# A change to a kernel

A Trainium2 kernel in raw Bass. Each change is traced through the code before it is run; then its result is given, and at the end why.

## The inputs

From the reference program:

~~~python
D_MODEL = 1024
BATCH = 1
SEQ = 256
DEPTH = 2
GRID_W = 64
CTX_LEN = 256
HEAD_DIM = 64
NA_HEADS = 8
NA_WIN_H = 8
NA_WIN_W = 16
GQA_Q_HEADS = 8
GQA_KV_HEADS = 2
GQA_REP = GQA_Q_HEADS // GQA_KV_HEADS
NA_WIDTH = NA_HEADS * HEAD_DIM
GQA_Q_WIDTH = GQA_Q_HEADS * HEAD_DIM
GQA_KV_WIDTH = GQA_KV_HEADS * HEAD_DIM
IN_SIZES = (NA_WIDTH, NA_WIDTH, NA_WIDTH, GQA_Q_WIDTH, GQA_KV_WIDTH, GQA_KV_WIDTH, D_MODEL, D_MODEL)
IN_COLS = sum(IN_SIZES)
IN_SPLITS = tuple(int(v) for v in np.cumsum(IN_SIZES)[:-1])
D_FF = -(-(8 * D_MODEL) // (3 * 256)) * 256
Q_BLOCK = 128
ROPE_THETA = 10000.0
EPS = 1e-6
SCALE = HEAD_DIM ** -0.5
CHUNK = 64
N_HEADS_FOX = 6
N_HEADS_SB = 5
N_HEADS_DSA = 5
W_FOX = N_HEADS_FOX * HEAD_DIM
W_SB = N_HEADS_SB * HEAD_DIM
W_DSA = N_HEADS_DSA * HEAD_DIM
KV_LATENT = 128
N_IDX_HEADS = 4
IDX_DIM = 64
TOPK_MAX = 256
ROPE_THETA_2 = 500000.0
ROPE_DIM = HEAD_DIM // 4
D_FF_2 = 2816
N_BRANCH = 3
_drawn_inputs = setup_inputs
def setup_inputs(seed=0):
    out = dict(first_inputs(seed))
    for name, value in second_inputs(seed + 1).items():
        if name != "x":
            out[name + "_2"] = value
    return out
def setup_inputs(seed=0):
    import zlib
    import numpy as np
    out = dict(_drawn_inputs(seed))
    spreads = {}
    factors = {'norm1': 4.241,
     'na_rpb': 4.119,
     'q_gain': 8.0,
     'k_gain': 7.967,
     'g_ffn1_2': 3.015,
     'g_kv_latent_2': 7.344,
     'g_idx_k_2': 4.015,
     'g_ffn2_2': 4.574,
     'g_final_2': 2.772}
    for name, (base, spread) in spreads.items():
        noise = np.random.default_rng([zlib.crc32(name.encode()), seed]).standard_normal(out[name].shape)
        drawn = base * np.exp(spread * noise) if base else spread * noise
        out[name] = __import__('jax').numpy.asarray(drawn.astype(out[name].dtype))
    for name, factor in factors.items():
        out[name] = (out[name] * factor).astype(out[name].dtype)
    return out
~~~

## The kernel

This version passes the check below. Parts that the changes do not touch are left out, as marked.

~~~python
import itertools
from contextlib import ExitStack
import concourse.bass as bass
import numpy as np
from concourse import mybir
F32 = mybir.dt.float32
F32R = mybir.dt.float32r
ALU = mybir.AluOpType
ACT = mybir.ActivationFunctionType
AX_X = mybir.AxisListType.X
P = 128
S = 256
# ... lines 13 to 27 left out
RING = 4
SLOT = 2048
# ... lines 30 to 32 left out
T_BANKS = (5, 6)
# ... lines 34 to 111 left out
class Piece:
    def __init__(self, n, s, src, length):
        self.n, self.s, self.length = n, s, length
        self.srcs = src if isinstance(src, list) else [(0, length, src)]
        self.slot, self.landed = n % RING, 0
# ... lines 117 to 120 left out
class Plan:
    def __init__(self):
        self.items, self.pieces, self.splits = [], [], []
# ... lines 124 to 128 left out
    def fill(self, bank, takers=1):
        f = Fill(bank, self.taken[bank], self.full[bank] + 1, self.taken[bank] + takers)
        self.full[bank], self.taken[bank] = f.full, f.taken
        return f
    def unread(self, bank, *n):
        return dict(bank=bank, room=self.taken[bank], n=n)
    def linear(self):
        self.lin += 1
        if (self.lin - 1) % LIN == self.held:
            self.lin += 1
        return self.fill((self.lin - 1) % LIN)
    def piece(self, src, length, split=True):
        p = Piece(len(self.pieces), len(self.splits) if split else None, src, length)
        self.in_slot[p.slot] += 16 * len(p.srcs)
        p.landed = self.in_slot[p.slot]
        self.pieces.append(p)
        if split:
            self.splits.append(p)
        return p
# ... lines 148 to 150 left out
    def look_ahead(self):
        done = 0
        for p in self.pieces:
# ... lines 154 to 160 left out
def hybrid_kernel(nc, xt, vec_d, con_d, tables_d, rpb, w, out):
    with ExitStack() as ctx:
# ... lines 163 to 166 left out
        def sem(name):
            return ctx.enter_context(nc.semaphore(name))
# ... lines 169 to 174 left out
        ring = [sb(f"ring{i}", SLOT) for i in range(RING)]
        w_hi = [sb(f"w_hi{i}", SLOT, F32R) for i in range(2)]
# ... lines 177 to 196 left out
        ring_lo = [over(f"ring_lo{i}", SLOT, r_at + 4 * SLOT * i) for i in range(RING)]
# ... lines 198 to 216 left out
        hroot2, turned_by2, relu_t = arena[:, 12428:12684], arena[:, 12684:13196], arena[:, 13196:13708]
        mg2_hi, mg2_lo = over("mg2_hi", KC * S, b_at), over("mg2_lo", KC * S, b_at + 4 * KC * S)
        gate_lo = over("gates_b", KC * S, h_at + 4 * KC * S, F32)
        gate_hi = over("gates_c", KC * S, l_at + 4 * KC * S, F32)
        def gates2(g):
            src, at = ((X, KC), (gate_lo, 0), (gate_hi, 0))[g // 8]
            return src[:, (at + g % 8) * S:(at + g % 8 + 1) * S]
        def gates1(l, g):
            if l == 0:
                src, at = (bias_t, g - 12) if g >= 12 else (arena, g if g < 8 else g + 6)
                return src[:, at * SQ:(at + 1) * SQ]
            if g < KC:
                return X[:, (KC + g) * S:(KC + g + 1) * S]
            at = (g - KC) * SQ + S + (2048 if g >= 12 else 0)
            return arena[:, at:at + S]
        first_mod_in = [arena[:, i * SLOT:(i + 1) * SLOT] for i in range(4)] + [bias_t[:, 0:SLOT], bias_t[:, SLOT:2 * SLOT], tables[:, 0:SLOT], prob_t]
        def normed(st, c):
            return y1[:, c * SQ:(c + 1) * SQ] if st["ahead"] else tmp[c % 4]
        def y1_hi(c, T):
            return (ya_hi if c < 4 else yb_hi)[:, c % 4 * SQ:c % 4 * SQ + T]
        def xs(c, s):
            return X[:, (s * KC + c) * S:(s * KC + c + 1) * S]
        def xt_of(c, T):
            return X[:, :].rearrange("p (s c t) -> p c s t", s=2, c=KC)[:, c, 0:T // S, :]
        def by_s(a, T):
            return a[:, 0:T].rearrange("p (s t) -> p s t", t=S)
        def low_of(d):
            c = d["c"]
            return h_hi[:, c * SQ + S:(c + 1) * SQ] if d["wide"] else at_T(h_lo, c, S)
        def high_of(d):
            c = d["c"]
            return h_hi[:, c * SQ:c * SQ + S] if d["wide"] else at_T(h_hi, c, S)
        def at_T(a, c, T, o=0, n=None):
            return a[:, c * T + o:c * T + o + (T if n is None else n)]
        def plain(a):
            return a.bitcast(F32)
        def v(name, at=0, n=1):
            return vec[:, VEC[name] + at:VEC[name] + at + n]
        def cn(name, a=0, b=None):
            block, o, n = CON[name]
            return (tables if block else con)[:, o + a:o + (n if b is None else b)]
        ident = cn("ident")
        s_tables, s_vec, s_con, s_x, s_rpb, s_kvup, s_out = (sem(n) for n in (
            "tables_landed", "vec_landed", "con_landed", "x_landed", "rpb_landed", "kvup_landed", "out_stored"))
        landed = [sem(f"slot{i}_landed") for i in range(RING)]
        mod_landed, mod_used = [sem(f"mod_piece{i}_landed") for i in range(2)], sem("mod_piece_used")
        first_landed, s_spread = [sem(f"first_mod{i}_landed") for i in range(8)], sem("spread_landed")
        summed_sel_ready, first_added, first_lo_in = sem("summed_sel_ready"), sem("first_squares_added"), sem("first_rows_in")
        mod_acc, mod_sums = sem("mod_products_added"), sem("mod_rows_summed")
        psum_full = [sem(f"psum{i}_full") for i in range(8)]
        psum_taken = [sem(f"psum{i}_taken") for i in range(8)]
        piece_begun, w_hi_ready, w_lo_ready = sem("piece_begun"), sem("w_hi_ready"), sem("w_lo_ready")
        setup, silu_c_ready, amp_ready = sem("setup"), sem("silu_c_ready"), sem("amp_ready")
        x_done, squares, sq_added, rstd_ready = (sem(n) for n in ("x_done", "squares", "squares_added", "rstd_ready"))
        h_hi_ready, h_lo_ready, norm_y, norm_full = (sem(n) for n in ("h_hi_ready", "h_lo_ready", "norm_y", "norm_full"))
        half_out, gate_in, hid_in = sem("half_copied"), sem("gate_scaled"), sem("hidden_in")
        silu_done, hid_hi_ready, hid_ready = sem("silu_done"), sem("hidden_hi_ready"), sem("hidden_ready")
        two_in, two_out, gains_ready = sem("two_norms_in"), sem("two_norms_out"), sem("gains_ready")
        hsquares, hrecips, rope_ready = sem("hsquares"), sem("hrecips"), sem("rope_ready")
        na_bias_ready, sel_ready, key_twice = sem("na_bias_ready"), sem("selection_ready"), sem("index_key_twice")
        keys_swapped, odd_lo_ready = sem("keys_swapped"), sem("odd_h_lo_ready")
        exp_r, recip_r, probs_r = sem("exp_ready"), sem("recip_ready"), sem("probs_ready")
        f_x, f_ln, f_ls = sem("forget_logits"), sem("forget_ln"), sem("log_sigmoid_ready")
        relu_r, relu_used = sem("relu_ready"), sem("relu_used")
        z_abs, z_exp, z_ln, z_sp, z_a = (sem(n) for n in (
            "sb_abs_ready", "sb_exp_ready", "sb_ln_ready", "sb_softplus_ready", "sb_a_ready"))
        sig_r, mg_part, mg_full, mg_hi_ready, mg_ready = (sem(n) for n in (
            "sigmoid_ready", "merged_part", "merged_full", "merged_hi_ready", "merged_ready"))
        y_hi_ready, y_ready, pad_ready = sem("y_hi_ready"), sem("y_ready"), sem("pad_ready")
        out_ready = sem("out_ready")
        dve_chain, act_chain = sem("dve_chain"), sem("act_chain")
        plan = Plan()
        add, fill, linear, piece, count = plan.add, plan.fill, plan.linear, plan.piece, plan.count
        feats, last_u, kv_last, units, own, loaded = {}, [None], [None], {}, [], []
        def mod_src(l, j, c):
            return w["mod"][l].rearrange("(u k) p n -> k p u n", k=2)[c // 4][:, 4 * j:4 * j + 4, c % 4 * 512:(c % 4 + 1) * 512]
        def first_src(half, v_, k):
            return w["mod"][0].rearrange("(u k) p n -> k p u n", k=2)[k][:, 2 * v_ + half, :].rearrange("p (u n) -> p u n", u=4)
        def mod_unit(l, j, aside=False, f=None, f2=None):
            f = f or fill(MOD_BANK)
            for c in range(KC):
                m = add("mod", l=l, j=j, c=c, f=f)
                if aside:
                    m.update(p=None, used=count("mod_used", 1 if c < KC - 1 else 0), **loaded[len(own)])
                    own.append(m)
                else:
                    m.update(p=piece(mod_src(l, j, c), SLOT, False))
                yield m
            add("mod_turn", l=l, j=j, of=f, f=f2 or linear())
        def mod_half(l, j, c):
            n, h, k = 4 * j + c // 4 * 2, c % 4 // 2, c % 2 * 2 * 512
            return w["mod"][l].rearrange("(n h) p m -> h p n m", h=2)[h][:, n:n + 2, k:k + 1024]
        def mod_rows(l, units):
            to_sum, to_turn, summed_by = [], [], {}
            def behind():
                for total in to_sum:
                    add("mod_sum", **total)
                turns = [add("mod_turn", l=l, j=t["j"], of=t["f"], f=fill(TURN_BANK)) for t in to_turn]
                to_turn[:] = [t for t in to_sum if t["half"]]
                to_sum.clear()
                return turns
            for j, vecs in units:
                f = fill(MOD_BANK)
                for c in range(KC):
# ... lines 321 to 325 left out
                    if c % 4 == 3:
                        total = dict(j=j, half=half, vecs=vecs, f=f, acc=m["acc"], sums=None if half else count("mod_sums"))
                        to_sum.append(total)
                        for slot in (0, 1) if vecs == 2 else (half,):
                            summed_by[slot] = total
# ... lines 331 to 333 left out
        def mod_loads(l, js, bufs, after=None, src=mod_src):
            for i in range(KC * len(js)):
                k = len(loaded)
                loaded.append(dict(buf=bufs[k % 2], slot=k % 2, landed=16 * (k // 2 + 1)))
# ... lines 338 to 348 left out
        def sums(T, two=False):
            direct = dict(alone=turns_of[0] % 2, sq=plan.counts["squares"]) if last_alone[0] else {}
            return dict(T=T, two=two, added=plan.counts["sq_added"], f=fill(V_BANK), n=count("norm"), **direct)
        def spread(T, two=False):
            return dict(f2=fill(T_BANKS[0]), g=fill(T_BANKS[1]) if two else None)
        def half_norm(l, which, s, stride=SQ):
            n = dict(l=l, which=which, s=s, stride=stride, f2=fill(T_BANKS[s]), g=None, base=plan.counts["h"], y=plan.counts.get("norm_y", 0),
# ... lines 356 to 370 left out
        def by_stream(tiles, terms, g, src, l, which, among, x_left=KC + 2):
            def tile(p, c, m, s, **kw):
                return add("resid", pieces=[p], tiles=[(c, linear())], T=S, s=s, how="mod", parts=[[(0, at, k) for at, k in terms(m)]],
                           g=g, xd=[None], halves=None, nxt=[prep(c, S, "stats", s=s)], src=src, **kw)
            last = tiles[-1][0]
            for i, (p, c, m) in enumerate(tiles):
# ... lines 377 to 379 left out
            for (p, c, m), (mids, first, behind) in zip(tiles, among):
# ... lines 381 to 403 left out
        def full_norm(T, l, which, ahead=False):
# ... lines 405 to 429 left out
        def feat(name, src, chunks, T, length=SLOT, fresh=None, norm=None, l=0):
            p = piece(src, length)
            together = fresh is not None and not norm
            both = [linear() for _ in chunks] if together else []
            for i, c in enumerate(chunks):
                f = both[i] if together else linear()
# ... lines 436 to 438 left out
                add("feat", name=name, p=p, c=c, i=i, n=len(chunks), T=T, f=f, fresh=fresh if i == 0 else None, norm=norm, l=l,
                    tiles=[f] if not together else [] if i else both, stride=S if name[0] == "2" else SQ)
                yield c
        def run_all(*tiles):
            for t in tiles:
                for _ in t:
                    pass
        def tok(name, src, n, length, cols, T, dst, scaled=False, n_out=None):
            ps_ = [piece(src[k], length) for k in range(n)]
            fs = [linear() if n == 1 else fill(3 + t) for t in range(T // P)]
            feats[name, 0] = fs[-1]
            add("tok", pieces=ps_, cols=cols, T=T, dst=dst, fs=fs, scaled=scaled, n=n_out or cols)
        def gate_up(src, i, T, fresh=None, norm=None, scaled=False, wide=False):
            p = piece(src, SLOT)
            a = linear()
            if norm:
                norm.update(sums(**norm["of"]))
            u = linear()
            if norm:
                norm.update(spread(**norm["of"]))
            add("gate_up", p=p, i=i, T=T, a=a, u=u, fresh=fresh, norm=norm, n=count("hid"), late=i > 0, scaled=count("gate_in") if scaled else None,
                wide=wide, silu=count("silu") if wide else None, halves=count("halves", 2) if wide else None, prev=last_u[0])
            last_u[0] = u
        last_prep = [None]
        def resid(srcs, tiles, T, how, parts, g=None, nxt=None):
            pieces, tiles = [piece(s, n) for s, n in srcs], [(c, linear()) for c in tiles]
            wide = how in ("half", "mod_wide")
            xd = [count("x_done") if wide else None for _ in tiles]
            halves = count("halves") if wide else None
            nxt = [prep(c, T, *nxt) if nxt else None for c, _ in tiles]
            add("resid", pieces=pieces, tiles=tiles, T=T, how=how, parts=parts, g=g, xd=xd, halves=halves, nxt=nxt,
                last=last_prep[0] if wide and tiles[0][0] else None)
            last_prep[0] = nxt[-1]
        def attention(pairs, behind=False):
            steps = []
            for p in pairs:
                p["steps"] = []
                for t in range(2):
                    a = count("step") - 1
                    p["steps"].append(dict(p=p, t=t, a=a, nk=P if p["causal"] and t == 0 else p["nk"],
                                           exp=count("exp", p["heads"]), first=p if t == 0 else {}))
                steps += p["steps"]
            return dict(steps=steps, i=0, split=[], behind=behind)
        def y_splits(split):
            for c, args in split:
                add("y_split", args=args, n=count("y"), after=c["V"], pad=c.get("pad"))
        def att(g, n=1, inside=False):
            for _ in range(n):
                steps, i = g["steps"], g["i"]
                if i >= len(steps) + 4:
                    return
                split, g["split"] = g["split"], []
                if not g["behind"]:
                    y_splits(split)
                g["i"] += 1
                if i < len(steps):
                    steps[i]["S"] = [fill(S_BANKS[h]) for h in range(steps[i]["p"]["heads"])]
                if 3 <= i < len(steps) + 3 and steps[i - 3]["t"] == 1:
                    p = steps[i - 3]["p"]
                    p["V"] = fill(V_BANK)
                    if p["done"]:
                        g["split"].append((p, p["done"]))
                if 2 <= i < len(steps) + 2:
                    steps[i - 2]["T"] = [fill(T_BANKS[h]) for h in range(steps[i - 2]["p"]["heads"])]
                if i < len(steps) + 3:
                    g["last"] = add("att", steps=steps, i=i, inside=inside)
                if g["behind"]:
                    y_splits(split)
        def rope(chunks, block, need=(), inside=False, bank=None):
            return add("rope", block=block, need=need, tb=turned_by if block == 1 else turned_by2, inside=inside,
                       chunks=[(b, a, low, fill(T_BANKS[i % 2] if bank is None else bank) if bank or not inside else linear(), count("rope")) for i, (b, a, low) in enumerate(chunks)])
        def head_norm(chunks, root, kv=False, low=(0,) * 5):
            parts = [[(s * S, s + 2 * (i == 4)) for s in range(c[2] // S)] for i, c in enumerate(chunks)]
            return dict(chunks=chunks, kv=kv, root=root, low=low, rows=min(P, 32 * len(chunks)), strips=(0, 1, 2, 3, 1), parts=parts, spread={},
                        n=count("hnorm"), sq=[count("hsquares") for _ in chunks])
        def head_squares(hn, *which):
            for i in which:
                add("head_squares", hn=hn, i=i)
        def head_sums(hn):
            hn["f"] = fill(T_BANKS[0])
            add("head_sums", hn=hn)
        def head_spread(hn, *which):
            hn["spread"].update((i, fill(T_BANKS[i % 2])) for i in which)
# ... lines 522 to 528 stand in the diff
            count("norm_y", KC - 1)
            count("sq_added", 0)
            banks = [[fill(b) for b in (MOD_BANK, TURN_BANK)] for _ in range(2)]
            turned = [fill(V_BANK) for _ in range(2)]
            def mod_in(half, *which):
                for v, k in which:
                    add("first_mod", half=half, v=v, k=k, f=banks[half][v])
                    if k:
                        add("first_row", v=v, f=banks[half][v])
            def turn(half):
                add("first_turn", half=half, of=banks[half], f=turned[half])
                n["amp", half] = count("amp")
            def split(j):
                i, half = order[j]
                add("first_split", p=tiles[i][0], half=half, j=j)
            def rows(*chunks):
                for c in chunks:
                    add("first_rows", n=n, c=c)
            def parts(i, *chunks):
                for c in chunks:
                    add("first_part", p=tiles[i][0], fs=tiles[i][1], c=c, j=order.index((i, c // 4)), n=n)
            add("first_squares")
            mod_in(0, (0, 0), (0, 1))
            add("first_norm", n=n)
            add("first_scaled", n=n, chunks=range(4))
            mod_in(0, (1, 0), (1, 1))
            turn(0)
            split(0)
            rows(0, 1)
            split(1)
            rows(2, 3)
            add("first_scaled", n=n, chunks=range(4, KC))
            split(2)
            split(3)
            parts(0, 0, 1, 2)
            mod_in(1, (0, 0), (0, 1))
            parts(0, 3)
            mod_in(1, (1, 0), (1, 1))
            parts(1, 0)
            turn(1)
            parts(1, 1, 2, 3)
            rows(4, 5, 6, 7)
            parts(0, 4, 5, 6, 7)
            parts(1, 4, 5, 6, 7)
            return banks[1][1], tiles
        def first_tiles_out(tiles):
            for i, (p, fs) in enumerate(tiles):
                if i:
# ... lines 577 to 580 left out
        def first_block(l):
# ... lines 582 to 591 left out
            k = feat("gk", f[6].rearrange("p (k n) -> p k n", k=KC)[:, :, DH:DH + P], [0], SQ, length=KC * P, fresh=fresh if last else None)
# ... lines 593 to 610 left out
            def values():
                run_all(feat("gvf", w["w_gv"][l][0], [0], SQ, length=KC * P))
                yield
                feats["gv", 0] = fill(V_BANK)
                yield add("gv", f=feats["gv", 0], after=feats["gvf", 0])
            gate_tiles = []
            if l == 0:
                for c in range(12, 16):
                    half = f[7 + c // 2].rearrange("p (k n) -> p k n", k=KC)[:, :, c % 2 * P:c % 2 * P + P]
                    gate_tiles.append(feat("gate", half, [c], T, length=KC * P, l=l))
# ... lines 621 to 627 left out
            if l == 0:
# ... lines 629 to 634 left out
                tok("nav", w["w_nav"][l], 2, SLOT, 512, SQ, nav)
# ... lines 636 to 646 left out
                def held_unit(j):
                    f = linear()
# ... lines 649 to 691 left out
                rope(ropes[2:3], 1, need=(hn["spread"][2],), bank=T_BANKS[1])
# ... lines 693 to 703 left out
            else:
# ... lines 705 to 736 left out
                tok("nav", w["w_nav"][l], 2, SLOT, 512, SQ, nav)
# ... lines 738 to 752 left out
            for u in range(4):
                pp = piece(w["pab"][l][u], SLOT)
                prods = [[linear() for b in range(2)] for m in range(2)]
# ... lines 756 to 758 left out
            if l == 0:
                mods = units[1, 0] = mod_rows(1, ((0, 2), (1, 1), (2, 1)))
                units[1] = mod_loads(1, range(3), (bias_t[:, 0:SLOT], bias_t[:, SLOT:2 * SLOT]), src=mod_half)
                some(units[1], 2)
            src = (h_hi, h_lo, SQ, "mg", plan.counts["mg"] - KC)
            for u in range(4 if last else 2):
                resid([(w["wo"][l][u], SLOT)], (2 * u, 2 * u + 1), T, "mod",
# ... lines 766 to 774 left out
            wo = [piece(w["wo"][l][u], SLOT) for u in (2, 3)]
# ... lines 776 to 797 left out
            out2 = [piece(down[2 * c + 1], 11 * P) for c in (6, 7)]
# ... lines 799 to 820 left out
        def second_block(l):
# ... lines 822 to 834 left out
            def index(t, *hs):
                return add("index", t=t, hs=hs, after=key_turned, twice=plan.counts["key_twice"], fs=[fill(T_BANKS[h % 2]) for h in hs],
                           n=[count("relu") for _ in hs], inside=True)
            def turned(chunk, bank, *need):
                return rope([chunk], 2, need=need, inside=True, bank=T_BANKS[bank])
# ... lines 840 to 846 left out
            def fox(*hs):
                for h in hs:
                    foxes.append(fill(T_BANKS[h % 2]))
                    add("fox_bias", h=h, f=foxes[-1], ls=plan.counts["fox_ls"])
            zs = []
            def stick_z(*hs):
                items = []
                for h in hs:
                    zs.append(fill(S_BANKS[h % 2]))
# ... lines 856 to 858 left out
            def stick_acc(*hs):
                for h in hs:
                    accs.append(fill(T_BANKS[h % 2]))
# ... lines 862 to 879 left out
            kv = [fill(b) for b in (T_BANKS[0], T_BANKS[1], V_BANK)]
# ... lines 881 to 887 left out
            among(feat(f"2f{l}", [(0, P, cols(5, 0, P))], [10], S, length=KC * P), lambda: {6: [index(0, 0, 1)], 16: [index(0, 2, 3)]})
# ... lines 889 to 910 left out
            def stick_pv(i):
                sv[i] = fill(V_BANK)
# ... lines 913 to 939 left out
                    elif c == 3:
                        stick_pv(1)
                        fox(2, 5)
                    elif c == 4:
                        add("index_end", n=count("sel"))
                        stick_pv(2)
                        fox(4)
                    elif c != 6:
                        if c == 5 or c == 7:
                            stick_split(c // 2 - 2)
                        att(g)
                    elif c == 6:
                        stick_split(2)
            att(g, 16)
            ydone = plan.counts["y"]
            for m in range(KC):
                p = piece(w["up"][l][m], 9 * P)
                add("merge2", m=m, p=p, fs=[linear() for _ in range(3)], y=ydone, mg=count("mg"), part=count("mg_part"),
                    sig=count("sig", 3))
            for u in range(4):
                resid([(w["out2"][l][u], SLOT)], (2 * u, 2 * u + 1), S, "plain",
                      [[(0, (k * 2 + m) * P, k) for k in range(KC)] for m in range(2)], None, ("wide", v("g_ffn2", 8 * l, 8)))
                plan.items[-1].update(src=(mg2_hi, mg2_lo, S, "mg", plan.counts["mg"] - KC))
            ffn(w["ffn2_in"][l], w["ffn2_out"][l], "half", None,
                ("stats",) if l else ("wide", v("g_ffn1", 8 * (l + 1), 8)), fresh=plan.counts["h"], norm=defer())
        for l in range(DEPTH):
            first_block(l)
            if l:
                add("tables", n=2, rope=plan.counts["rope"])
        for l in range(DEPTH):
            second_block(l)
        add("end", unread=plan.unread(MOD_BANK, 9, 3, 0), **dict(sums(S), **spread(S)))
        plan.look_ahead()
        items, splits = plan.items, plan.splits
        block = ctx.enter_context(nc.Block())
        @block.sync
        def _(sp):
            sp.dma_start(vec[:, :], vec_d).then_inc(s_vec, 16)
            for s in range(2):
                sp.dma_start(X[:, s * KC * S:(s + 1) * KC * S].rearrange("p (c t) -> p c t", c=KC), xt[s]).then_inc(s_x, 16)
            sp.dma_start(con[:, 0:CON["spread"][1]], con_d[:, 0:CON["spread"][1]]).then_inc(s_con, 16)
            def first_mod(half):
                for i in range(4):
                    sp.dma_start(first_mod_in[4 * half + i].rearrange("p (u n) -> p u n", u=4),
                                 first_src(half, i // 2, i % 2))\
                        .then_inc(first_landed[4 * half + i], 16)
            first_mod(0)
            for p in plan.pieces:
# ... lines 988 to 995 stand in the diff
                        u = src.shape[1]
                        dst = dst.rearrange("p (u n) -> p u n", u=u)[:, :, a:a + src.shape[2]]
                    sp.dma_start(dst, src).then_inc(landed[p.slot], 16)
            for k in range(4):
                sp.wait_ge(out_ready, 2 * k + 2)
                sp.dma_start(out[:, 2 * k:2 * k + 2, :], arena[:, 2 * k * S:(2 * k + 2) * S].rearrange("p (c t) -> p c t", c=2))\
                    .then_inc(s_out, 16)
            sp.wait_ge(s_out, 64)
        @block.tensor
        def _(pe):
            begun, hi_seen, lo_seen, spread_seen = set(), {}, {}, []
            pe.wait_ge(setup, 4)
            def unread(n, bank=2):
                for _ in range(n):
                    pe.matmul(ps[bank][:, 0:P], ones[:, :], ones[:, :], start=True, stop=True)
            def between(st, i):
                if "unread" in st:
                    u = st["unread"]
                    if i == 0:
                        pe.wait_ge(psum_taken[u["bank"]], u["room"])
                    unread(u["n"][i], u["bank"])
            def room(f):
                if f.room:
                    pe.wait_ge(psum_taken[f.bank], f.room)
            def taken(*fs):
                for f in fs:
                    pe.wait_ge(psum_taken[f.bank], f.taken)
            def run(p, mm):
                if p.n not in begun:
                    begun.add(p.n)
                    mm.then_inc(piece_begun, 1)
            def product(fs, n, groups, fresh=None, need=None, at_col=0, mids={}, more=False, hold=False, odd=None):
                for f in fs:
                    room(f)
                left = [3 * sum(len(terms) for _, terms in groups)] * len(fs)
                first, at_mm = left[0], 0
                for p, terms in groups:
                    hi_w, lo_w = w_hi[p.s % 2], ring_lo[p.slot]
                    by_chunk = fresh is not None or need
                    if by_chunk:
                        order = [(*parts, t, k) for t in terms for parts in (("hi", "hi"), ("lo", "hi"), ("hi", "lo")) for k in range(len(fs))]
                    else:
                        order = [("hi", part, t, 0) for t in terms for part in ("hi", "lo")] + [("lo", "hi", t, 0) for t in terms]
                    for wpart, part, (at, hi, lo, rows, c), k in order:
                        h = 1 if not by_chunk or at[k] + P > p.length // 2 else 0
                        for part_of, seen, ready in (("hi", hi_seen, w_hi_ready), ("lo", lo_seen, w_lo_ready)):
                            if wpart == part_of and seen.get(p.n, -1) < h:
                                seen[p.n] = h
                                pe.wait_ge(ready, 2 * p.s + h + 1)
                        if fresh is not None and wpart == "hi" and k == 0:
# ... lines 1046 to 1066 left out
            def product_wide(fs, groups, fresh=None, need=None, odd=None):
# ... lines 1068 to 1072 left out
                for p, terms in groups:
# ... lines 1074 to 1076 left out
                    for wpart, at, both, c in order:
                        h = 1 if not by_chunk or at + P > p.length // 2 else 0
# ... lines 1079 to 1090 left out
                        wt, cols = (w_hi[p.s % 2], SQ) if wpart == "hi" else (ring_lo[p.slot], S)
# ... lines 1092 to 1163 left out
            def pe_first_part(st):
# ... lines 1165 to 1170 left out
                for wpart, part in (("hi", "hi"), ("lo", "hi"), ("hi", "lo")):
# ... lines 1172 to 1175 left out
                    wt, src = w_hi[p.s % 2] if wpart == "hi" else ring_lo[p.slot], h_hi if part == "hi" else h_lo
# ... lines 1177 to 1184 left out
            def pe_mod(st):
# ... lines 1186 to 1189 left out
                pe.wait_ge(*((landed[p.slot], p.landed) if p else (mod_landed[st["slot"]], st["landed"])))
                src = ring[p.slot] if p else st["buf"]
# ... lines 1192 to 1227 left out
            def pe_feat(st):
                if st["tiles"]:
                    product(st["tiles"], st["T"], from_h(st["p"], [(st["i"] + k) * P for k in range(len(st["tiles"]))], st["T"],
# ... lines 1231 to 1233 left out
            def pe_gate_up(st):
# ... lines 1235 to 1243 left out
                for i, f in enumerate((st["a"], st["u"])):
                    if st["wide"]:
# ... lines 1246 to 1251 left out
                        continue
# ... lines 1253 to 1255 left out
            def pe_tok(st):
                T, cols, n = st["T"], st["cols"], len(st["pieces"])
                per, at_mm, mids = KC // n, 0, st.get("mids", {})
                for j, p in enumerate(st["pieces"]):
# ... lines 1260 to 1262 left out
                    for wt, parts in ((w_hi[p.s % 2], (h_hi, h_lo)), (ring_lo[p.slot], (h_hi,))):
# ... lines 1264 to 1291 left out
            def pe_head_spread(st):
# ... lines 1293 to 1299 left out
                for s in range(2):
                    for i in st["which"]:
                        parts, f, j = hn["parts"][i], hn["spread"][i], hn["strips"][i]
                        if s < len(parts):
                            at, k = parts[s]
                            a = slice(32 * j, 32 * j + 32)
# ... lines 1306 to 1316 left out
            def pe_att(st):
                steps, at = st["steps"], st["i"]
                def scores(i):
# ... lines 1320 to 1327 left out
                    for h, f in enumerate(sp_["S"]):
                        room(f)
                        a = slice(DH * h + p.get("low", 0), DH * h + p.get("low", 0) + DH)
# ... lines 1331 to 1382 left out
            def pe_resid(st):
                hi, lo, stride, ready, base = st["src"]
                if st["halves"]:
                    (c, f), = st["tiles"]
                    groups = [(p, [(at, hid_both[:, i * SQ:(i + 1) * SQ], i) for j, at, i in st["parts"][0] if j == jp])
                              for jp, p in enumerate(st["pieces"])]
                    product_wide((f,), groups, need=(hid_ready, base) if c == 0 else None)
                    return
                tiles, parts = [[f] for _, f in st["tiles"]], [[[x] for x in p] for p in st["parts"]]
                first = st["tiles"][0][0] == 0
                if first and len(tiles) == 2:
                    tiles, parts = [tiles[0] + tiles[1]], [list(zip(*st["parts"]))]
                for m, fs in enumerate(tiles):
                    o = (st.get("s") or 0) * S
                    groups = [(p, [([x[1] for x in xs], at_T(hi, k, stride, o, st["T"]), at_T(lo, k, stride, o, st["T"]), P, k)
                                   for xs in parts[m] for i, _, k in xs[:1] if i == j]) for j, p in enumerate(st["pieces"])]
# ... lines 1399 to 1418 left out
            def pe_index(st):
# ... lines 1420 to 1423 left out
                for h, f in zip(st["hs"], st["fs"]):
                    room(f)
                    a = slice(DH * (h % 2), DH * (h % 2) + DH)
# ... lines 1427 to 1429 left out
            def pe_stick_z(st):
# ... lines 1431 to 1433 left out
                a = slice(DH * (h % 2), DH * (h % 2) + DH)
# ... lines 1435 to 1466 left out
                    do[st["kind"]](st)
        @block.scalar
        def _(act):
            chain, split = [0], [0]
            def link(ins):
                chain[0] += 1
                ins.then_inc(act_chain, 1)
                act.wait_ge(act_chain, chain[0])
            def full(f):
                act.wait_ge(psum_full[f.bank], f.full)
            def taken(f):
                act.wait_ge(psum_taken[f.bank], f.taken)
            def ahead(p):
                while split[0] < p.ahead:
                    q = splits[split[0]]
                    split[0] += 1
                    act.wait_ge(landed[q.slot], q.landed)
                    if q.s >= 2:
                        act.wait_ge(piece_begun, splits[q.s - 2].n + 2)
                    n = q.length // 2
                    for h in range(2):
                        act.activation(w_hi[q.s % 2][:, h * n:(h + 1) * n], ring[q.slot][:, h * n:(h + 1) * n], ACT.Copy)\
                            .then_inc(w_hi_ready, 1)
            act.wait_ge(s_vec, 16)
            act.wait_ge(setup, 4)
            act.activation(silu_c[:, :].rearrange("p (c s) -> p s c", s=32)[:, 0:2, :],
                           vec[:, VEC["c"]:VEC["c"] + 16].rearrange("p (s c) -> p s c", s=2), ACT.Silu)\
                .then_inc(silu_c_ready, 1)
            act.wait_ge(s_x, 32)
            def act_prep(d):
                c, T = d["c"], d["T"]
                if d["kind"] in ("defer", "final"):
                    act.activation(high_of(d), xs(c, 0), ACT.Copy, scale=d["g"][:, c:c + 1]).then_inc(h_hi_ready, 1)
                j, s = d["j"], d["s"]
                if j >= 3:
                    act.wait_ge(sq_added, d["free"])
                dst = sq_sum if j == 0 else sq[j % 2]
                if s is not None:
                    act.activation(dst[:, s * S:(s + 1) * S], xs(c, s), ACT.Square).then_inc(squares, 1)
                    return
                act.activation(by_s(dst, T), xt_of(c, T), ACT.Square).then_inc(squares, 1)
                if d["kind"] == "final":
                    act.activation(dst[:, S:2 * S], xs(c, 0), ACT.Square, scale=v("final_norm", c)).then_inc(squares, 1)
            def act_first_squares(st):
                for c in range(KC):
                    act.activation(by_s(y1[:, c * SQ:(c + 1) * SQ], SQ), xt_of(c, SQ), ACT.Square).then_inc(squares, 1)
            def act_first_norm(st):
# ... lines 1514 to 1520 stand in the diff
            def act_first_rows(st):
                n, c = st["n"], st["c"]
                act.wait_ge(amp_ready, n["amp", c // 4])
                if c < KC - 1:
                    act.wait_ge(norm_y, c + 1)
                else:
                    taken(n["f2"])
                for s in range(2):
                    ins = act.activation(at_T(h_hi, c, SQ, s * S, S), y1[:, c * SQ + s * S:c * SQ + (s + 1) * S], ACT.Identity,
                                         scale=amp[0][:, 2 * c + s:2 * c + s + 1], bias=mod[0][:, 2 * c + s:2 * c + s + 1])
                ins.then_inc(h_hi_ready, 1)
            def act_first_out(st):
                c, f = st["c"], st["f"]
                full(f)
                act.activation(at_T(naq, c, SQ), ps[f.bank][:, 0:SQ], ACT.Copy, scale=SCALE).then_inc(psum_taken[f.bank], 1)
            def act_root(n):
                f, nt = n["f"], n["T"] // P
                full(f)
                if not n["two"]:
                    o = n.get("s", 0) * 2
                    act.activation(rstd[:, o:o + nt], ps[f.bank][:, 0:nt], ACT.Sqrt, scale=1.0 / D, bias=eps_t[:, :])\
                        .then_inc(psum_taken[f.bank], 1)
                    return
                act.activation(sums2[:, 2:4], ps[f.bank][:, 2:4], ACT.Copy)
                act.activation(sums2[:, 0:2], ps[f.bank][:, 0:2], ACT.Sqrt, scale=1.0 / D, bias=eps_t[:, :])\
                    .then_inc(psum_taken[f.bank], 1)
                act.wait_ge(two_in, 1)
                act.activation(stat[:, 14:16], stat[:, 12:14], ACT.Sqrt, scale=1.0 / D, bias=eps_t[:, :]).then_inc(two_out, 1)
            def act_half_row(st):
                act_root(st["n"])
            def act_half_chunk(st):
                n, c = st["n"], st["k"]
                l, which, s = n["l"], n["which"], n["s"]
                if c < KC:
                    if c < KC - 1:
                        act.wait_ge(norm_y, n["y"] + c + 1)
                    else:
                        taken(n["f2"])
                    t, b = tmp[c % 4][:, s * S:(s + 1) * S], 48 * which + 2 * c + s
                    act.activation(high_row(n, c), t, ACT.Identity, bias=mod[l][:, b:b + 1]).then_inc(h_hi_ready, 1)
                    if c % 2:
                        act.activation(t, t, ACT.Identity, bias=mod[l][:, b:b + 1]).then_inc(norm_full, 1)
            def act_norm(st):
                act_root(st)
                act_apply(st)
            def act_apply(st):
                T, m, a = st["T"], mod[st["l"]], amp[st["l"]]
# ... lines 1568 to 1585 left out
            def act_feat(st):
# ... lines 1587 to 1592 left out
                dst = gates1(st["l"], c) if st["name"] == "gate" else at_T(
                    dict(naq=naq, nak=nak, gq=gq, gk=gk, gvf=spare)[st["name"]], c, SQ, 0, T)
                full(f)
                act.activation(dst, ps[f.bank][:, 0:T], ACT.Copy, scale=SCALE if st["name"] == "naq" else 1.0)\
                    .then_inc(psum_taken[f.bank], 1)
            def act_tok(st):
                for p in st["pieces"]:
                    ahead(p)
                for t, f in enumerate(st["fs"]):
                    full(f)
                    act.activation(st["dst"][:, t * st["cols"]:t * st["cols"] + st["n"]], ps[f.bank][:, 0:st["n"]], ACT.Copy,
# ... lines 1604 to 1646 left out
            def act_resid(st):
                if st["halves"]:
                    ((c, f),), (d,), (n,) = st["tiles"], st["nxt"], st["xd"]
                    for p, e in zip(st["pieces"], (st["last"], None)):
# ... lines 1651 to 1659 left out
                for p in () if st.get("quiet") else st["pieces"]:
                    ahead(p)
                for d, n, (_, f) in zip(st["nxt"], st["xd"], st["tiles"]):
# ... lines 1663 to 1749 left out
            def act_kvup(st):
                for f, dst, n in zip(st["fs"], (kc2, vc2[:, 0:DH], vc2[:, DH:2 * DH]), (S, DH, DH)):
                    full(f)
                    act.activation(dst, ps[f.bank][:, 0:n], ACT.Copy).then_inc(psum_taken[f.bank], 1)
# ... lines 1754 to 1802 left out
        def _(pool):
# ... lines 1804 to 1824 left out
            def pool_mod_load(st):
# ... lines 1826 to 1834 left out
                pool.dma_start(st["buf"][:, 0:SLOT].rearrange("p (u n) -> p u n", u=st["src"].shape[1]), st["src"]).then_inc(mod_landed[st["slot"]], 16)
# ... lines 1836 to 1895 left out
        def _(dve):
# ... lines 1897 to 1905 left out
            def ahead(p, keep=0):
                while split[0] < 2 * p.ahead - keep:
                    q, h = splits[split[0] // 2], split[0] % 2
                    split[0] += 1
                    n = q.length // 2
                    c = slice(h * n, (h + 1) * n)
                    dve.wait_ge(w_hi_ready, 2 * q.s + h + 1)
                    dve.tensor_tensor(ring_lo[q.slot][:, c], ring[q.slot][:, c], plain(w_hi[q.s % 2][:, c]), ALU.subtract)\
# ... lines 1914 to 1953 left out
            def dve_first_split(st):
                p, half = st["p"], st["half"]
                a = slice(half * SLOT // 2, (half + 1) * SLOT // 2)
                dve.wait_ge(w_hi_ready, st["j"] + 1)
                dve.tensor_tensor(ring_lo[p.slot][:, a], ring[p.slot][:, a], plain(w_hi[p.s][:, a]), ALU.subtract).then_inc(w_lo_ready, 1)
# ... lines 1959 to 1980 left out
            def dve_mod_acc(st):
# ... lines 1982 to 1986 left out
                dve.wait_ge(mod_landed[st["slot"]], st["landed"])
                n = st["acc"] - 2 * vecs
                for k in range(2):
                    by_k = st["buf"][:, 0:SLOT].rearrange("p (n k m) -> p k n m", n=2, k=2)[:, k]
# ... lines 1991 to 2045 left out
            def dve_half_chunk(st):
                n, c = st["n"], st["k"]
                s, f = n["s"], n["f2"]
                half = slice(s * S, (s + 1) * S)
# ... lines 2050 to 2100 left out
            def dve_feat(st):
# ... lines 2102 to 2108 left out
                dst = gates2(c) if gate else feat2[:, c * S:(c + 1) * S]
                full(f)
                if not gate and (c < 3 or 6 <= c < 9 or 12 <= c < 15):
                    ins = dve.scalar_tensor_tensor(dst, ps[f.bank][:, 0:S], SCALE, row[:, 0:S], ALU.mult, ALU.mult)
                else:
                    ins = dve.tensor_tensor(dst, ps[f.bank][:, 0:S], row[:, 0:S], ALU.mult)
                ins.then_inc(psum_taken[f.bank], 1)
            def dve_tok(st):
                for p in st["pieces"]:
# ... lines 2118 to 2131 left out
            def dve_gate_up(st):
                T, i, a, u = st["T"], st["i"], st["a"], st["u"]
                if st["wide"]:
# ... lines 2135 to 2140 left out
                    add_half(a, i % 2, st["halves"] - 1, 0)
# ... lines 2142 to 2144 left out
                    add_half(u, 2 + i % 2, st["halves"], S)
# ... lines 2146 to 2172 left out
            def dve_resid(st):
# ... lines 2174 to 2179 left out
                if st["halves"]:
                    ((c, f),), (d,) = st["tiles"], st["nxt"]
                    t = tmp[c % 4][:, 0:S]
                    for p, e in zip(st["pieces"], (st["last"], None)):
# ... lines 2184 to 2186 left out
                    add_half(f, c % 4, st["halves"], 0)
# ... lines 2188 to 2197 left out
                for p in () if st.get("quiet") else st["pieces"]:
                    ahead(p)
                T = st["T"]
                for c, f in st["tiles"]:
# ... lines 2202 to 2241 left out
            def dve_att(st):
# ... lines 2243 to 2249 left out
                def softmax_in(i):
# ... lines 2251 to 2259 left out
                    for h, f in enumerate(sp_["S"]):
                        full(f)
                        if i >= 2 and h < steps[i - 2]["p"]["heads"]:
                            dve.wait_ge(psum_full[T_BANKS[h]], steps[i - 2]["T"][h].full)
# ... lines 2264 to 2373 left out
            def by_t(do_t):
                for t in range(2):
                    o = slice(t * S, t * S + (t + 1) * P)
# ... lines 2377 to 2383 left out
            def dve_index_end(st):
                by_t(lambda t, o: dve.tensor_scalar(sel_bias[:, o], score[:, o], 0.5 * TAKEN, NEG, ALU.is_gt, ALU.mult))
                for t in range(2):
                    o = slice(t * S, t * S + (t + 1) * P)
# ... lines 2388 to 2422 left out
def layout(inputs):
# ... lines 2424 to 2430 left out
    def gate_up(m):
        return m.reshape(KC, P, 2, FT, P).transpose(3, 1, 0, 2, 4).reshape(FT, P, SLOT)
# ... lines 2433 to 2441 left out
    def branches(pa, pb):
        t = [m.reshape(4, P, 4, S).transpose(2, 1, 0, 3) for m in (pa, pb)]
        return np.stack(t, 2).reshape(4, P, SLOT)
# ... lines 2445 to 2466 left out
    weights = {
        "mod": [a["w_mod"][l].reshape(2, 4, P, 12, 512).transpose(3, 0, 2, 1, 4).reshape(24, P, SLOT) for l in L],
# ... lines 2469 to 2517 left out
~~~

## The check

Each version is built for the chip and then run in the instruction-level simulator with its race detector on. The run must end, and the outputs must be finite and agree with the reference within bounds. A version can fail by a data race, a semaphore race, a deadlock, NaN or inf, wrong values, a read of memory that it has not written, or a refusal by the build. The simulator fills memory that was never written with NaN and refuses most reads of bytes that still belong to an earlier tile.

## Change 1, to the kernel above

~~~diff
--- before.py
+++ after.py
@@ -522,7 +522,8 @@
             add("head_spread", hn=hn, which=which)
         def first_tiles(f):
             n = dict(sq=count("squares", KC), f=fill(V_BANK), f2=fill(T_BANKS[0]), T=SQ, two=False, n=count("norm"), ahead=True)
-            tiles = [(piece(f[i], SLOT), [linear(), linear() if i == 0 else fill(T_BANKS[1])]) for i in range(2)]
+            halves = [slice(0, SLOT // 2), slice(SLOT // 2, SLOT)]
+            tiles = [(piece([(a.start, SLOT // 2, f[i][:, a]) for a in halves], SLOT), [linear(), linear() if i == 0 else fill(T_BANKS[1])]) for i in range(2)]
             order = [(i, half) for half in range(2) for i in range(2)]
             n.update(y=0, y_taken=n["f2"], h=0)
             count("h", KC)
@@ -988,8 +989,15 @@
                 if p.n == 2:
                     first_mod(1)
                     sp.dma_start(con[:, CON["spread"][1]:], con_d[:, CON["spread"][1]:]).then_inc(s_spread, 16)
+                    for q in plan.pieces[0:2]:
+                        a, n, src = q.srcs[1]
+                        sp.dma_start(ring[q.slot][:, a:a + n], src).then_inc(landed[q.slot], 16)
                 if p.n >= RING:
                     sp.wait_ge(piece_begun, p.n - RING + 2)
+                if p.n < 2:
+                    a, n, src = p.srcs[0]
+                    sp.dma_start(ring[p.slot][:, a:a + n], src).then_inc(landed[p.slot], 16)
+                    continue
                 for a, n, src in p.srcs:
                     dst = ring[p.slot][:, 0:p.length]
                     if len(src.shape) == 3:
@@ -1514,7 +1522,7 @@
                 act_root(st["n"])
             def act_first_split(st):
                 p, half = st["p"], st["half"]
-                act.wait_ge(landed[p.slot], p.landed)
+                act.wait_ge(landed[p.slot], p.landed - 16 * (1 - half))
                 a = slice(half * SLOT // 2, (half + 1) * SLOT // 2)
                 act.activation(w_hi[p.s][:, a], ring[p.slot][:, a], ACT.Copy).then_inc(w_hi_ready, 1)
                 split[0] = 2
~~~

### Trace

1. The hunks in order.
   - `first_tiles`: pieces 0 and 1 get a two-entry source list, columns 0:1024 and 1024:2048 of `f[i]`.
   - Sync engine, `p.n == 2`: after `first_mod(1)` and the `con` load, two new DMAs put `q.srcs[1]` of pieces 0 and 1 into `ring[0]` and `ring[1]`, each incrementing `landed[q.slot]` by 16.
   - Sync engine, `p.n < 2`: only `srcs[0]` is loaded, +16 on the same `landed[p.slot]`, then `continue`.
   - `act_first_split`: the wait becomes `p.landed - 16 * (1 - half)`.

2. Counts. `piece` does `self.in_slot[p.slot] += 16 * len(p.srcs)`, so pieces 0 and 1 have `landed` = 32 in slots 0 and 1. Half 0 waits for 16 and half 1 for 32. Two DMAs of 16 per slot reach 32, so no wait starves. Piece 4 in slot 0 then expects 48, and its one plain load supplies it. The totals agree.

3. Shapes. `f[6].rearrange("p (k n) -> p k n", k=KC)` shows that the `f` sources are two-dimensional, so `f[i][:, a]` is [128, 1024] and fits `ring[q.slot][:, a:a + n]` with a = 0 or 1024 and n = 1024. Both sides are fp32 rows of 4 KiB. Every column of a slot is written once, so unwritten memory is not an issue if the waits are honest.

4. Sync queue by hand. `first_mod(0)` issues four loads.
   - p.n = 0: no `RING` wait, `ring[0][:, 0:1024]`, `landed[0]` += 16, continue.
   - p.n = 1: the same for slot 1.
   - p.n = 2: `first_mod(1)`, the rest of `con`, then `ring[0][:, 1024:2048]` with `landed[0]` += 16, and slot 1 likewise.
   - p.n = 3: one ordinary load.
   - p.n = 4: the first wait, `sp.wait_ge(piece_begun, 2)`.

   No wait stands between the first and second DMA on `landed[0]`, nor between those on `landed[1]`.

5. Question: does `landed[0] >= 16` prove that columns 0:1024 are in place? The Trainium skill's page on DMA says that a transfer's 16 is the sum of separate +1 writes from engines that finish independently, that completion is not FIFO per issuing engine, and that two DMAs in flight on one semaphore can let a wait for the earlier one pass on the later one's increments. Here 128 partitions use 16 engines. Fifteen counts of the first half plus one of the second also make 16, with one engine's eight partitions still absent. Issuing on the same queue does not exclude this. The suspicion stays open.

6. Can something else close it? The two DMAs would need separation, for instance the second issued only after the half-0 wait. The sync engine waits on nothing before that issue; `piece_begun` comes only at p.n = 4. The five or so loads issued between them delay the second in practice but order nothing. So the wait in `act_first_split` with half = 0 can be met by different sets of increments, for both slots.

7. Comparison with the other loads. `s_x` is waited for only at 32, its full total. `s_out` is waited for only at 64. The `first_landed` loads have eight separate semaphores, and `s_con` and `s_spread` are split in two. For ordinary pieces `landed` counts all sources, and a slot's next piece waits for `piece_begun`. The new value 16 of 32 is thus an intermediate wait over two concurrent DMAs of a kind not found among these.

8. Remaining places. The DVE's `dve_first_split` follows `w_hi_ready` at `st["j"] + 1`, so it inherits the scalar engine's wait. Order is (0,0), (1,0), (0,1), (1,1); the half-1 waits at 32 are full totals and sound. Later splits start at index 2 through `split[0] = 2`, so no other printed wait uses these two pieces. Whether the reload of slot 0 by piece 4 always follows the later half-1 split depends on `pe_first_part`, whose deciding lines are left out.

9. Weighing. Counts, shapes and the end of the run fit. The fault is the shared `landed[slot]`: the half-0 wait at 16 lies between two unordered increments of 16. It is structural on every schedule, and a detector of semaphore races meets it at the first half-0 split. Stale `ring` data read through that wait would be a consequence of the same fault, so a semaphore race is the forecast.

Verdict before the run: it fails with a semaphore race (chance of passing: 8 in 100).

### Result

The version failed with a semaphore race.

~~~text
SemaphoreRace: Activation (I-17560) waits for semaphore $107 slot0_landed >= 16, which can be met by SP (I-76) (incremented it to 16) and also by SP (I-83) (incremented it to 32): on hardware the wait may pass after either.
~~~

## Trying a fix

Step 9 found this fault: $107 `slot0_landed` gets 16 from I-76, piece 0's first half, and reaches 32 through I-83, its second, while I-17560 waits for 16. Slot 1 has the same slip. Each second half needs its own semaphore, and `in_slot` must not count it.

~~~diff
--- before.py
+++ after.py
@@ -138,7 +138,7 @@
             self.lin += 1
         return self.fill((self.lin - 1) % LIN)
-    def piece(self, src, length, split=True):
+    def piece(self, src, length, split=True, apart=0):
         p = Piece(len(self.pieces), len(self.splits) if split else None, src, length)
-        self.in_slot[p.slot] += 16 * len(p.srcs)
+        self.in_slot[p.slot] += 16 * (len(p.srcs) - apart)
         p.landed = self.in_slot[p.slot]
         self.pieces.append(p)
@@ -260,4 +260,5 @@
             "tables_landed", "vec_landed", "con_landed", "x_landed", "rpb_landed", "kvup_landed", "out_stored"))
         landed = [sem(f"slot{i}_landed") for i in range(RING)]
+        late_landed = [sem(f"slot{i}_late_landed") for i in range(2)]
         mod_landed, mod_used = [sem(f"mod_piece{i}_landed") for i in range(2)], sem("mod_piece_used")
         first_landed, s_spread = [sem(f"first_mod{i}_landed") for i in range(8)], sem("spread_landed")
@@ -524,5 +525,5 @@
             n = dict(sq=count("squares", KC), f=fill(V_BANK), f2=fill(T_BANKS[0]), T=SQ, two=False, n=count("norm"), ahead=True)
             halves = [slice(0, SLOT // 2), slice(SLOT // 2, SLOT)]
-            tiles = [(piece([(a.start, SLOT // 2, f[i][:, a]) for a in halves], SLOT), [linear(), linear() if i == 0 else fill(T_BANKS[1])]) for i in range(2)]
+            tiles = [(piece([(a.start, SLOT // 2, f[i][:, a]) for a in halves], SLOT, apart=1), [linear(), linear() if i == 0 else fill(T_BANKS[1])]) for i in range(2)]
             order = [(i, half) for half in range(2) for i in range(2)]
             n.update(y=0, y_taken=n["f2"], h=0)
@@ -992,5 +993,5 @@
                     for q in plan.pieces[0:2]:
                         a, n, src = q.srcs[1]
-                        sp.dma_start(ring[q.slot][:, a:a + n], src).then_inc(landed[q.slot], 16)
+                        sp.dma_start(ring[q.slot][:, a:a + n], src).then_inc(late_landed[q.slot], 16)
                 if p.n >= RING:
                     sp.wait_ge(piece_begun, p.n - RING + 2)
@@ -1523,5 +1524,5 @@
             def act_first_split(st):
                 p, half = st["p"], st["half"]
-                act.wait_ge(landed[p.slot], p.landed - 16 * (1 - half))
+                act.wait_ge(*((late_landed[p.slot], 16) if half else (landed[p.slot], p.landed)))
                 a = slice(half * SLOT // 2, (half + 1) * SLOT // 2)
                 act.activation(w_hi[p.s][:, a], ring[p.slot][:, a], ACT.Copy).then_inc(w_hi_ready, 1)
~~~

Each half-0 wait now sees only its first-half load, and each half-1 wait sees a semaphore incremented once. With `apart=1`, piece 0 counts 16 and piece 4 counts 32, matching the loads. Two more semaphores should fit. The remaining risk is the reload of slots 0 and 1: its order after the half-1 splits likely rests on `piece_begun` in left-out lines, as it did before the change. Chance of passing: 90 in 100.

The patched version passed the check.

The run confirms that separate semaphores cure the fault and that the counts and semaphores fit; it was not run on a chip. No overlap is given up: half 0 still waits for its own load alone. "sees only its first-half load" holds if the reload comes after the half-0 wait, since piece 4 also increments `landed[0]`, behind the `piece_begun` wait. "piece 4 counts 32" and the reload order rest on left-out lines, the latter as the forecast says. "Each second half needs its own semaphore" is stricter than the rule: one semaphore would also be safe if the second half were issued only after the half-0 wait, or only after the first half's full count.

## Why change 1 failed

The wait of I-17560 for 16 does not count the 16 of I-83, and those increments are ordered neither after the wait nor after the 16 of I-76, so they can help to fill the count before the first half has landed. The rule is in the message; the Trainium skill's DMA page gives the reason. Before the change, one load per piece brought `landed` to 16, and both halves waited for it. That page records stale partitions read on trn2 under such sharing. This kernel on a chip: not run.

The trace in hindsight. Step 5 decided it, and step 6 closed the escape by finding no wait of the sync engine before the second issue.

The totals 32 and 16 recount correctly; 48 does so if piece 4 has one source, which the printed lines do not show. The result settles that issue order on one queue does not excuse the wait at 16.

Step 8's "no other printed wait uses these two pieces" holds only for waits on `landed`: `ahead` of the scalar engine also waits for `piece_begun` at `splits[q.s - 2].n + 2`, which names pieces 0 and 1 when `q.s` is 2 or 3. Step 8's doubt about reloading slot 0 rests on left-out lines of `pe_first_part`; the patched version keeps the `piece_begun` wait before that reload and passed the check.

To carry over. When one load is split into two DMAs, check whether a wait for the first part's count can also be filled by the second DMA on the same semaphore. More generally, an increment that a `wait_ge` does not count is safe when it is ordered after the wait, or after the increments that the wait counted. It races when it is ordered after neither and can help to fill the count, and issuing two DMAs on one queue gives neither order.
